# A change to a kernel

A Trainium2 kernel in raw Bass. Each change is traced through the code before it is run; then its result is given, and at the end why.

## The inputs

From the reference program:

~~~python
D_MODEL = 1024
BATCH = 1
SEQ = 1024
DEPTH = 1
D_POOL = D_MODEL
POOL_WINDOWS = (2, 4, 8, 16)
POOL_GROUPS = len(POOL_WINDOWS)
POOL_GROUP_WIDTH = D_POOL // POOL_GROUPS
D_SSM = D_MODEL
SSM_GROUP = 16
SSM_GROUPS = D_SSM // SSM_GROUP
SSM_STATE = 64
DT_MIN = 1e-3
DT_MAX = 1e-1
RMS_EPS = 1e-6
IN_SPLITS = (D_POOL, 2 * D_POOL, 2 * D_POOL + D_SSM, 2 * D_POOL + 2 * D_SSM,
             2 * D_POOL + 2 * D_SSM + D_MODEL)
IN_COLS = 2 * D_POOL + 2 * D_SSM + 2 * D_MODEL
kernel_name = 'hybrid_pool_s5_gated_block'
_drawn_inputs = setup_inputs
def setup_inputs(seed: int = 0) -> dict:
    key = jax.random.key(seed)
    ks = jax.random.split(key, 24)
    f32 = jnp.float32
    def nrm(k, shape, s):
        return jax.random.normal(k, shape, f32) * s
    G, P, H = SSM_GROUPS, SSM_STATE, SSM_GROUP
    n_idx = jnp.arange(P, dtype=f32)
    return {
        'x': nrm(ks[0], (BATCH, SEQ, D_MODEL), 1.0),
        'c': nrm(ks[1], (BATCH, D_MODEL), 1.0),
        'w_ada': nrm(ks[2], (DEPTH, D_MODEL, 3 * D_MODEL), 0.5 * D_MODEL ** -0.5),
        'b_ada': nrm(ks[3], (DEPTH, 3 * D_MODEL), 0.02),
        'norm_pre': 1.0 + nrm(ks[4], (DEPTH, D_MODEL), 0.02),
        'norm_post': 1.0 + nrm(ks[5], (DEPTH, D_MODEL), 0.02),
        'w_in': nrm(ks[6], (DEPTH, D_MODEL, IN_COLS), D_MODEL ** -0.5),
        'pool_w': nrm(ks[7], (DEPTH, POOL_GROUPS, POOL_GROUP_WIDTH, POOL_GROUP_WIDTH),
                      POOL_GROUP_WIDTH ** -0.5),
        'pool_scale': 1.0 + nrm(ks[8], (DEPTH, D_POOL), 0.02),
        'ssm_a_re': -0.5 + nrm(ks[9], (DEPTH, G, P), 0.01),
        'ssm_a_im': math.pi * n_idx + nrm(ks[10], (DEPTH, G, P), 0.01),
        'ssm_log_dt': jax.random.uniform(ks[11], (DEPTH, G), f32,
                                         math.log(DT_MIN), math.log(DT_MAX)),
        'ssm_b_re': nrm(ks[12], (DEPTH, G, P, H), (2 * H) ** -0.5),
        'ssm_b_im': nrm(ks[13], (DEPTH, G, P, H), (2 * H) ** -0.5),
        'ssm_c_re': nrm(ks[14], (DEPTH, G, H, P), P ** -0.5),
        'ssm_c_im': nrm(ks[15], (DEPTH, G, H, P), P ** -0.5),
        'ssm_d': nrm(ks[16], (DEPTH, G, H), 0.5),
        'glu_w': nrm(ks[17], (DEPTH, D_SSM, D_SSM), D_SSM ** -0.5),
        'glu_b': nrm(ks[18], (DEPTH, D_SSM), 0.02),
        'w_branch_pool': nrm(ks[19], (DEPTH, D_POOL, D_MODEL), D_POOL ** -0.5),
        'w_branch_ssm': nrm(ks[20], (DEPTH, D_SSM, D_MODEL), D_SSM ** -0.5),
        'w_out': nrm(ks[21], (DEPTH, D_MODEL, D_MODEL), D_MODEL ** -0.5),
    }
def setup_inputs(seed=0):
    import zlib
    import numpy as np
    out = dict(_drawn_inputs(seed))
    spreads = {}
    factors = {'norm_pre': 6.655,
     'norm_post': 22.46,
     'pool_scale': 25.821,
     'ssm_a_re': 64.0,
     'ssm_a_im': 43.256,
     'ssm_log_dt': 50.68,
     'ssm_b_re': 61.04,
     'ssm_b_im': 61.2,
     'ssm_c_re': 59.496,
     'ssm_c_im': 61.12,
     'glu_w': 6.216,
     'glu_b': 64.0}
    for name, (base, spread) in spreads.items():
        noise = np.random.default_rng([zlib.crc32(name.encode()), seed]).standard_normal(out[name].shape)
        drawn = base * np.exp(spread * noise) if base else spread * noise
        out[name] = __import__('jax').numpy.asarray(drawn.astype(out[name].dtype))
    for name, factor in factors.items():
        out[name] = (out[name] * factor).astype(out[name].dtype)
    return out
~~~

## The kernel

This version passes the check below. Parts that the changes do not touch are left out, as marked.

~~~python
from contextlib import ExitStack
import concourse.bass as bass
from concourse import mybir
from concourse.alu_op_type import AluOpType as ALU
ACT = mybir.ActivationFunctionType
F32 = mybir.dt.float32
F32R = mybir.dt.float32r
I32 = mybir.dt.int32
P = 128
D = 1024
KT = D // P
SEQ = 1024
CH = 8
# ... lines 14 to 16 left out
SG = 16
NS = 64
GB = P // SG
# ... lines 20 to 30 left out
for a in range(0, KT, 2):
    HOST += [("gp", a), ("bp", a), ("gp", a + 1), ("ga", a), ("ga", a + 1), ("bp", a + 1)]
# ... lines 33 to 38 left out
NP = len(PAIRS)
FILL = {0: [("zs", 7)], 2: [("zp", 4)], 4: [("zp", 5)], 6: [("zp", 6)], 7: [("zp", 7)]}
USES, JOBS = list(FIRST), list(FIRST)
for m in range(KT):
    USES += [("up", m)] + FILL.get(m, [])
    JOBS += [("up", m)] + ([("pp", m - 2), ("pp", m - 1)] if m in (2, 4, 6) else []) + FILL.get(m, [])
JOBS += [("pp", 6), ("pp", 7)]
for a in range(0, KT, 2):
    JOBS += [("bp", a), ("bp", a + 1)]
USES += [("bp", n) for n in range(KT)]
# ... lines 49 to 53 left out
USE = {u: p for p, u in enumerate(USES)}
# ... lines 55 to 59 left out
P1, P2, P6, P5, P3, P4, P7 = range(7)
S_ORDER = []
for j in range(NP):
    S_ORDER += [(j, P1), (j, P2)] + ([(j - 1, P4), (j - 1, P3)] if j else []) + [(j, P6), (j, P5), (j, P7)]
# ... lines 64 to 66 left out
for j in range(NP):
    now, then = [(j, P5), (j, P3)] if j else [], [(j, P7), (j, P4)] if j else []
    W_ORDER += now + ([(j + 1, P1), (j + 1, P2)] if j + 1 < NP else []) + then + ([(j + 1, P6)] if j + 1 < NP else [])
# ... lines 70 to 76 left out
CHUNK_AT, n = {}, 0
for j in range(NP - 1):
    for place in ("a",) if j in (0, NP - 2) else ("a", "b"):
        CHUNK_AT[j, place] = CHUNKS[n]
# ... lines 81 to 108 left out
def build(nc, x, c_d, cols_d, consts_d, a_re_d, a_im_d, log_dt_d, bc_d, w_ada_d, wstream_d, pool_d, w_out_d, out):
    ctx = ExitStack()
    with ctx:
# ... lines 112 to 183 left out
        v = ssm("v", [P, GB, CH, SG])
        vt = ssm("vt", [P, GB, CH, SG])
        win_new = at("win_new", [P, GB, P], p1[0])
        cos_p = ssm("cos_p", [P, GB, NC])
        wout_new = at("wout_new", [P, GB, CH, SG], p1[0])
# ... lines 189 to 191 left out
        bc = ssm("bc", [P, 5, GB, SG])
# ... lines 193 to 196 left out
        ks = ssm("ks", [P, GB, SG])
        dk = ssm("dk", [P, GB, SG])
# ... lines 199 to 205 left out
        wout = ssm("wout", [P, GB, CH, SG])
        taps = ssm("taps", [P, GB, CH, SG])
# ... lines 208 to 220 left out
        vta = ssm("vta", [P, GB, CH, SG])
# ... lines 222 to 237 left out
        eye_c = at("eye_c", [P, GB, P + SG], cur[0])
# ... lines 239 to 254 left out
        def bank_of(j, i):
            if i in (P5, P3):
# ... lines 257 to 260 left out
        turned = [(psa, HALF * (g // 3) + (P + SG) * (g % 3)) for g in range(6)] + [(psb, (P + SG) * g) for g in range(2)]
# ... lines 262 to 270 left out
        k_d = scratch("k_d", [KT, SG, GB, CH, SG])
# ... lines 272 to 297 left out
        dve_step, pool_step = sem("dve_step"), sem("pool_step")
# ... lines 299 to 308 left out
        k_taken, k_ready, k_stored = sem("k_taken"), sem("k_ready"), sem("k_stored")
# ... lines 310 to 316 left out
        z_ready, z_used, sq_ready = sem("z_ready"), sem("z_used"), sem("sq_ready")
        y_done, y_taken, y_stored = sem("y_done"), sem("y_taken"), sem("y_stored")
# ... lines 319 to 536 left out
        def store_out(sp, t, n=0, part=slice(0, D)):
# ... lines 538 to 540 left out
        def _(sp):
# ... lines 542 to 548 left out
            def load_pair(j):
                if j == 0:
                    sp.wait_ge(mm_done, JOB[USES[2]] + 1)
                elif j == 1:
                    for s in range(2):
                        sp.wait_ge(raw_free[s], (len(FIRST) + 1 - s) // 2)
                elif j == 2:
# ... lines 556 to 597 left out
            def load_cf(b):
                sp.dma_start(cf[:, :, :], coef_d[b].rearrange("p (g f) -> p g f", f=CF)[:, :, 0:IO]).then_inc(coef_in, 16)
                sp.dma_start(bc[:, :, :, :], bc_d[b].rearrange("p (q g h) -> p q g h", q=5, h=SG)).then_inc(coef_in, 16)
# ... lines 601 to 604 left out
            def made(chunk):
                kind, b = chunk
                if kind == "cos":
                    sp.wait_ge(cos_ready, b + 1)
                    sp.dma_start(cos_d[b], (cos_p if b < LAST_TABLE else cos_pa)[:, :, :].rearrange("p g c -> p (g c)")).then_inc(cos_stored, 16)
                elif kind == "sin":
                    sp.wait_ge(sin_ready, b + 1)
                    sp.dma_start(sin_d[b], (sin_p if b < LAST_TABLE else sin_pa)[:, :, :].rearrange("p g c -> p (g c)")).then_inc(sin_stored, 16)
                    if b + 1 < LAST_TABLE:
                        load_cfp(b + 1)
                elif kind == "in":
                    sp.wait_ge(win_ready, b + 1)
                    sp.dma_start(win_d[b], win_new[:, :, :].rearrange("p g q -> p (g q)")).then_inc(win_stored, 16)
                else:
                    sp.wait_ge(wout_ready, b + 1)
# ... lines 620 to 628 stand in the diff
                if kind == "us":
                    sp.wait_ge(c11_done, j + 1)
                    sp.wait_ge(c22_done, j + 1)
                    sp.wait_ge(c12_done, j + 1)
                else:
                    sp.wait_ge(func_done, 2 * (j - 3))
                sp.dma_start(pair_d[kind][a], gt[j % 2][:, :]).then_inc(pair_stored[j % 2], 16)
                sp.dma_start(pair_d[kind][a + 1], rt[j % 2][:, :]).then_inc(pair_stored[j % 2], 16)
            load_pair(1)
            sp.wait_ge(coef_stored, 16)
            load_cf(0)
            load_cfp(0)
            store_gs(7)
            sp.wait_ge(job_out[slot(("zs", 0))], evicted(("zs", 0)))
            sp.dma_start(zs_d[0], gt[0][:, :]).then_inc(zs_stored, 16)
            for j in range(NP):
                if (j - 1, "b") in CHUNK_AT:
                    made(CHUNK_AT[j - 1, "b"])
                if (j, "a") in CHUNK_AT:
                    made(CHUNK_AT[j, "a"])
                if j + 2 < NP:
                    load_pair(j + 2)
                if j == NP - 1:
                    pair_read(NP - 2)
                    sp.wait_ge(win_stored, 16 * KT)
                    sp.wait_ge(wout_stored, 16 * KT)
                    sp.wait_ge(cos_stored, 16 * LAST_TABLE)
                    sp.wait_ge(sin_stored, 16 * LAST_TABLE)
                    sp.wait_ge(a_done, KT)
                    for k in range(4):
                        sp.dma_start(b12[:, k, :], b12_d[k]).then_inc(b12_in, 16)
                    for p in (len(FIRST), len(FIRST) + 1):
# ... lines 661 to 666 stand in the diff
                src = u_d[b].rearrange("(g h) (t c) -> t h g c", h=SG, t=CH)
                for t in range(CH):
                    sp.dma_start(u_in[b % 2][SG * t:SG * t + SG, :, :], src[t]).then_inc(u_loaded[b % 2], 16)
            def load_wout(b):
                sp.dma_start(wout[:, :, :, :].rearrange("p g t h -> p (g t h)"), wout_d[b]).then_inc(wout_in, 16)
            def load_taps(b):
                for t in range(CH):
                    sp.dma_start(taps[SG * t:SG * t + SG, :, 0:CH - t, :], k_d[b][:, :, t:CH, :]).then_inc(taps_in, 16)
            def load_tables(b):
                src = slice(NS * (b % 2), NS * (b % 2) + NS)
                for dst, table in ((cos_t[b % 2], cos_d[b // 2]), (sin_t[b % 2], sin_d[b // 2])):
                    for r in range(2):
                        sp.dma_start(dst[NS * r:NS * r + NS, :, :].rearrange("p g c -> p (g c)"), table[src]).then_inc(tables_in[b % 2], 16)
            def load_pw(i):
# ... lines 681 to 690 left out
            load_w(USE["up", 0] + 2)
            load_w(USE["up", 0] + 3)
# ... lines 693 to 697 left out
            for m in range(KT):
# ... lines 699 to 708 left out
                load_w(USE["up", m] + 4)
# ... lines 710 to 715 left out
                if m + 2 < KT:
                    sp.wait_ge(cos_stored, 16 * (m // 2 + 2))
                    sp.wait_ge(sin_stored, 16 * (m // 2 + 2))
                    sp.wait_ge(sq_ready, m + 1)
# ... lines 720 to 723 left out
                for u in FILL.get(m, ()):
                    if u != ("zp", 7):
                        load_w(USE[u] + 4)
# ... lines 727 to 730 left out
                if n >= 2:
                    sp.wait_ge(yz_done, n - 1)
                sp.dma_start(zs_t[n % 2][:, :], zs_d[n]).then_inc(zs_in[n % 2], 16)
            def load_y(w):
                sp.wait_ge(y_stored, 16 * CH * (2 * w + 2))
                for n in (2 * w, 2 * w + 1):
                    sp.dma_start(y_raw[:, n, :], y_d[n]).then_inc(y_loaded[w], 16)
            p = USE["bp", 0]
            for s in range(2):
                sp.wait_ge(pair_stored[s], 32 * ((NP - 1 - s) // 2))
            sp.wait_ge(job_out[slot(("pp", 7))], evicted(("pp", 7)))
            sp.wait_ge(in_lo_done, 3)
            load_gp(0)
            sp.dma_start(silu_row[:, :], c_d).then_inc(c_in, 16)
# ... lines 745 to 750 stand in the diff
            for n in range(KT):
                sp.wait_ge(job_out[slot(("bp", n))], evicted(("bp", n)))
                if n + 1 < KT:
                    load_gp(n + 1)
                load_w(p + n + 4)
                sp.dma_start(m1_d[n], rt[n % 2][:, :]).then_inc(m1_stored[n % 2], 16)
                if n + 1 < 4:
                    load_y(n + 1)
                if n + 1 < KT:
                    load_zs(n + 1)
            for p in range(USE["bp", 0] + KT + 4, USE["bs", 3]):
                load_w(p)
                if p == USE["bp", 0] + KT + 6:
                    for n in range(2):
# ... lines 765 to 775 left out
            for n in range(KT):
# ... lines 777 to 779 left out
                if n + 3 < KT:
                    load_w(USE["bs", n + 3])
# ... lines 782 to 800 left out
        def _(act):
            fn = nc.scalar.activation
            def split_hi(p):
                act.wait_ge(raw_in[p % 2], 16 * (p // 2) + 16)
                if p != 2 and previous(p) is not None:
                    act.wait_ge(mm_done, previous(p) + 1)
                fn((wx_hi if p == 2 else w_hi[p % 2])[:, :, :], raw[p % 2][:, :, :], ACT.Copy).then_inc(hi_done, 1)
# ... lines 808 to 840 left out
            split_hi(0)
# ... lines 842 to 845 left out
            split_hi(1)
# ... lines 847 to 850 left out
            for k in range(2, KT):
# ... lines 852 to 855 left out
                if k == 2:
                    split_hi(2)
# ... lines 858 to 869 left out
            for n in range(KT):
# ... lines 871 to 875 left out
                if n + 2 < len(FIRST):
                    split_hi(n + 2)
# ... lines 878 to 884 left out
            def from_sum(i):
                return {P5: 0, P6: 1, P3: 2, P7: 3}.get(i)
            def pair_high(j, i):
                o = 7 * j + i
                s = from_sum(i)
                if s is None:
                    act.wait_ge(pair_in[j % 2], 32 * (j // 2) + 32)
                    if j == 0:
                        act.wait_ge(coef_stored, 16)
                else:
                    act.wait_ge(pair_sum, 4 * j + s + 1)
                if o >= RING:
                    act.wait_ge(st_done, S_POS[divmod(o - RING, 7)] + 1)
                elif o >= 4:
                    act.wait_ge(mm_done, JOB[FIRST[-1 if o < 6 else -2]] + 1)
                u = pair_weights(j)
                src = {P1: u[:, 0, 0:4, :], P2: u[:, 0, 4:8, :], P4: u[:, 1, 4:8, :]}.get(i)
                if src is None:
                    src = r_f[o % RING // 4][:, o % 4, :].rearrange("p (k m) -> p k m", m=P)
                fn(r_hi[o % RING // 4][:, o % 4, :].rearrange("p (k m) -> p k m", m=P), src, ACT.Copy).then_inc(pair_hi, 1)
            def copy_p1(j):
                act.wait_ge(pair_stored[j % 2], 32 * (j // 2))
                if j == 0:
                    act.wait_ge(zs_stored, 16)
                if j == 1:
                    act.wait_ge(gs_stored[1], 16 * 4)
                act.wait_ge(st_done, S_POS[j, P1] + 1)
                fn(gt[j % 2][:, 0:HALF], bank_of(j, P1), ACT.Copy).then_inc(p1_copied, 1)
            def copy_u2(j):
                act.wait_ge(st_done, S_POS[j, P6] + 1)
                fn(gt[j % 2][:, HALF:D], bank_of(j, P6), ACT.Copy).then_inc(u2_copied, 1)
            def copy_p5(j):
                act.wait_ge(st_done, S_POS[j, P5] + 1)
                fn(rt[j % 2][:, HALF:D], bank_of(j, P5), ACT.Copy).then_inc(p5_copied, 1)
            def pair_func(j):
                return {"us": (ACT.Copy, 1.0), "gp": (ACT.Tanh, 0.5)}.get(PAIRS[j][0], (ACT.Silu, 1.0))
# ... lines 921 to 929 left out
            def func_c11_c12(j):
                if PAIRS[j][0] != "us":
                    func, scale = pair_func(j)
                    act.wait_ge(c11_done, j + 1)
                    act.wait_ge(c12_done, j + 1)
                    fn(gt[j % 2][:, :], gt[j % 2][:, :], func, scale=scale).then_inc(func_done, 1)
            def prep_out(chunk):
                if chunk is None or chunk[0] != "in":
                    return
                b = chunk[1]
                act.wait_ge(a_done, b + 1)
                act.wait_ge(cos_stored, 16)
                act.wait_ge(win_stored, 16 * b)
                six = psa[:, :].rearrange("p (a n) -> p a n", a=2)[:, :, 0:3 * (P + SG)].rearrange("p a (g n) -> p a g n", g=3)
                two_ = psb[:, 0:2 * (P + SG)].rearrange("p (g n) -> p g n", g=2)
                fn(win_new[:, 0:6, :].rearrange("p (a g) q -> p a g q", a=2), six[:, :, :, 0:P], ACT.Copy)
                fn(win_new[:, 6:GB, :], two_[:, :, 0:P], ACT.Copy).then_inc(win_ready, 1)
                act.wait_ge(k_stored, 16 * CH * b)
                fn(ks[:, 0:6, :].rearrange("p (a g) h -> p a g h", a=2), six[:, :, :, P:P + SG], ACT.Copy)
                fn(ks[:, 6:GB, :], two_[:, :, P:P + SG], ACT.Copy).then_inc(k_taken, 1)
            t_high(2)
# ... lines 951 to 984 stand in the diff
                    split_hi(USE["up", 0])
                copy_p5(j)
                if more:
                    pair_high(j + 1, P6)
            func_c22(NP - 1)
            split_hi(USE["up", 0] + 1)
            c21(NP - 1)
            func_c11_c12(NP - 1)
            def swap_x(m):
                act.wait_ge(x_done, m + 1)
                act.wait_ge(sq_ready, m)
                sw2 = sw[:, :, :].rearrange("p g c -> p (g c)")
                fn(sw2[0:NS, :], psa[NS:P, :], ACT.Copy)
                fn(sw2[NS:P, :], psa[0:NS, :], ACT.Copy, scale=-1.0).then_inc(swapped, 1)
            def swap_z(m):
                act.wait_ge(z_ready, m + 1)
                fn(sw[0:NS, :, :], st[NS:P, :, :], ACT.Copy)
                fn(sw[NS:P, :, :], st[0:NS, :, :], ACT.Copy, scale=-1.0).then_inc(swapped, 1)
            def y_out(m):
                act.wait_ge(y_done, m + 1)
                act.wait_ge(y_stored, 16 * CH * m)
                fn(y_act[:, :, :].rearrange("p g c -> p (g c)"), psb[:, :], ACT.Gelu_apprx_tanh).then_inc(y_taken, 1)
            def store_y(m):
                act.wait_ge(y_taken, m + 1)
                dst = y_d[m].rearrange("(g h) (t c) -> t h g c", h=SG, t=CH)
                for r in range(CH):
                    act.dma_start(dst[CH - 1 - r], y_act[SG * r:SG * r + SG, :, :]).then_inc(y_stored, 16)
            def pool_high(m):
                i = m // 2
                act.wait_ge(pooled, m + 1)
                if i and m % 2 == 0:
                    act.wait_ge(mm_done, JOB["pp", m - 1] + 1)
                fn(pool_hi[:, m % 2, :].rearrange("p (t c) -> p t c", c=NC), by_residue(pb if i % 2 == 0 else pa),
                   ACT.Copy).then_inc(pool_hi_done, 1)
            act.wait_ge(st_done, len(S_ORDER))
            act.wait_ge(pads_ready, 4)
            for m in range(KT):
                i = m // 2
                if m:
                    act.wait_ge(pooled, m)
# ... lines 1025 to 1033 stand in the diff
                    act.wait_ge(pw_in, 16 * i + 16)
# ... lines 1035 to 1042 stand in the diff
                        act.wait_ge(sin_ready, LAST_TABLE + 1)
                    elif u == ("zp", 4):
                        act.wait_ge(cos_stored, 16 * (LAST_TABLE + 1))
                        act.wait_ge(sin_stored, 16 * (LAST_TABLE + 1))
                    elif u == ("zp", 6):
                        act.wait_ge(zs_stored, 32)
                    elif u == ("zp", 7):
                        act.wait_ge(pooled, KT)
                    evac(u, dst, ACT.Silu)
                    if u != ("zp", 7):
                        split_hi(USE[u] + 2)
# ... lines 1054 to 1066 stand in the diff
            following = [("bp", n) for n in range(2, KT)] + [("gl", 0), ("gl", 1)]
            act.wait_ge(c_in, 32)
            act.wait_ge(y_taken, KT)
            fn(psb[:, :], silu_row[:, :], ACT.Silu).then_inc(silu_ready, 1)
            for i, u in enumerate(following):
                if i:
                    split_hi(USE[u])
                if i < 4:
                    act.wait_ge(y_loaded[i], 32)
                    act.wait_ge(y_stored, 16 * CH * KT)
                    for n in (2 * i, 2 * i + 1):
                        fn(y_hi[:, n, :], y_raw[:, n, :], ACT.Copy).then_inc(in_hi_done, 1)
            for n in range(KT):
                act.wait_ge(yz_done, KT)
                act.wait_ge(job_out[slot(("bp", 7))], evicted(("bp", 7)))
# ... lines 1082 to 1084 left out
                split_hi(USE[("gl", n + 2) if n + 2 < KT else ("bs", n + 2 - KT)])
# ... lines 1086 to 1093 left out
            for n in range(KT - 1):
                if n < KT - 2:
                    split_hi(USE["bs", n] + 2)
# ... lines 1097 to 1121 left out
        def _(dve):
# ... lines 1123 to 1208 left out
            def t_low(k):
                dve.wait_ge(t_hi_done, k + 1)
                tt(t_lo[:, k, :, :], t_f[:, k, :, :], t_hi[:, k, :, :].bitcast(F32), ALU.subtract).then_inc(t_done, 1)
# ... lines 1212 to 1219 left out
            t_low(0)
            t_sums(2)
            t_low(1)
# ... lines 1223 to 1234 left out
            def cosines(e):
# ... lines 1236 to 1239 left out
                elif e == 2:
# ... lines 1241 to 1246 left out
            def sines(e):
                if e == 1:
                    dve.wait_ge(wout_stored, 16 * KT)
                elif e == 2:
# ... lines 1251 to 1256 left out
            def in_weights(b):
# ... lines 1258 to 1261 left out
                did(tt(vt4, bcast(cf[:, :, 8:16], 3, SG), bcast(bc[:, 1, :, :], 2, CH), ALU.mult))
                did(ts(eye_c[:, :, P:P + SG], bc[:, 2, :, :], sign, None, ALU.mult))
                do(tt(v[:, :, :, :], bcast(cf[:, :, 0:8], 3, SG), bcast(bc[:, 0, :, :], 2, CH), ALU.mult))
                tt(v[:, :, :, :], v[:, :, :, :], vt4, ALU.add).then_inc(v_ready, 1)
            def out_weights(b):
# ... lines 1267 to 1270 left out
                did(tt(dk[96:P, :, :], bc[96:P, 4, :, :], dmask[96:P, :].unsqueeze(1).broadcast_to((32, GB, SG)),
                       ALU.mult))
                did(tt(vt4, bcast(cf[:, :, 24:32], 3, SG), bcast(bc[:, 3, :, :], 2, CH), ALU.mult))
                do(tt(w, bcast(cf[:, :, 16:24], 3, SG), bcast(bc[:, 2, :, :], 2, CH), ALU.mult))
                tt(w, w, vt4, ALU.add).then_inc(wout_ready, 1)
            def first_tap(chunk):
                if chunk is None or chunk[0] != "out":
                    return
                b = chunk[1]
                dve.wait_ge(k_taken, b + 1)
                tt(ks[96:P, :, :], ks[96:P, :, :], dk[96:P, :, :], ALU.add).then_inc(k_ready, 1)
            def prepare(chunk):
                if chunk is not None:
                    {"cos": cosines, "sin": sines, "in": in_weights, "out": out_weights}[chunk[0]](chunk[1])
# ... lines 1285 to 1289 left out
            def pair_slot(j, i):
# ... lines 1291 to 1293 left out
                elif o >= 4:
                    dve.wait_ge(mm_done, JOB[FIRST[-1 if o < 6 else -2]] + 1)
            def sum1(j):
                dve.wait_ge(pair_in[j % 2], 32 * (j // 2) + 32)
                pair_slot(j, P5)
                tt(ring_lo(j, P5)[0], quarter(j, 1, 0), quarter(j, 1, 4), ALU.add).then_inc(pair_sum, 1)
            def sum2(j):
                pair_slot(j, P6)
                dve.wait_ge(pair_sum, 4 * j + 1)
                tt(ring_lo(j, P6)[0], ring_lo(j, P5)[0], quarter(j, 0, 0), ALU.subtract).then_inc(pair_sum, 1)
            def sum4(j):
                pair_slot(j, P3)
                dve.wait_ge(pair_sum, 4 * j + 2)
                tt(ring_lo(j, P3)[0], quarter(j, 0, 4), ring_lo(j, P6)[0], ALU.subtract).then_inc(pair_sum, 1)
            def sum3(j):
                pair_slot(j, P7)
                tt(ring_lo(j, P7)[0], quarter(j, 0, 0), quarter(j, 1, 0), ALU.subtract).then_inc(pair_sum, 1)
            def pair_low(j, i):
                dve.wait_ge(pair_hi, W_POS[j, i] + 1)
                full, lo, hi = ring_lo(j, i)
                src = {P1: (0, 0), P2: (0, 4), P4: (1, 4)}.get(i)
                if src is not None:
                    full = quarter(j, *src)
                tt(lo, full, hi.bitcast(F32), ALU.subtract).then_inc(pair_lo, 1)
            def c22(j):
                dve.wait_ge(st_done, S_POS[j, P7] + 1)
                dve.wait_ge(p5_copied, j + 1)
                tt(rt[j % 2][:, HALF:D], rt[j % 2][:, HALF:D], bank_of(j, P7), ALU.add).then_inc(c22_done, 1)
            def c11(j):
                dve.wait_ge(st_done, S_POS[j, P2] + 1)
                dve.wait_ge(p1_copied, j + 1)
                tt(gt[j % 2][:, 0:HALF], gt[j % 2][:, 0:HALF], bank_of(j, P2), ALU.add).then_inc(c11_done, 1)
            def c12(j):
                dve.wait_ge(st_done, S_POS[j, P3] + 1)
                dve.wait_ge(u2_copied, j + 1)
                tt(gt[j % 2][:, HALF:D], gt[j % 2][:, HALF:D], bank_of(j, P3), ALU.add).then_inc(c12_done, 1)
            pair_low(0, P1)
            pair_low(0, P2)
# ... lines 1332 to 1339 stand in the diff
            sum3(0)
            pair_low(0, P7)
            for j in range(NP):
                more = j + 1 < NP
                if j:
# ... lines 1345 to 1355 stand in the diff
                    pair_low(j, P7)
                    c12(j - 1)
                    pair_low(j, P4)
                first_tap(CHUNK_AT.get((j, "a")))
                prepare(CHUNK_AT.get((j, "b")))
                if more:
                    sum1(j + 1)
                    sum2(j + 1)
                    sum4(j + 1)
                    pair_low(j + 1, P6)
                else:
                    dve.wait_ge(b12_hi, 1)
                    tt(bop[:, 1, 1, :, :], b12[:, :, :], bop[:, 1, 0, :, :].bitcast(F32), ALU.subtract).then_inc(b12_lo, 1)
            split_lo(USE["up", 0])
            c22(NP - 1)
            split_lo(USE["up", 0] + 1)
            c12(NP - 1)
            dve.wait_ge(k_stored, 16 * CH * KT)
            nc.vector.memset(taps[:, :, :, :], 0.0).then_inc(taps_zero, 1)
            dve.wait_ge(st_done, len(S_ORDER))
            nc.vector.memset(sq[:, :, 0:1], 0.0).then_inc(pads_ready, 1)
            for z in (pu, pa, pb):
                nc.vector.memset(z[:, 0:PAD], 0.0).then_inc(pads_ready, 1)
            dve.wait_ge(pads_ready, 4)
            flat = lambda a: a[:, :, :].rearrange("p g c -> p (g c)")
            def rotate_in(m):
                dve.wait_ge(tables_in[m % 2], 64 * (m // 2) + 64)
                dve.wait_ge(swapped, 2 * m + 1)
                did(tt(flat(sw), flat(sw), flat(sin_t[m % 2]), ALU.mult))
                tt(flat(st), psa[:, :], flat(cos_t[m % 2]), ALU.mult).then_inc(x_taken, 1)
# ... lines 1386 to 1391 stand in the diff
                    if g < GB - 1:
                        did(ins)
                ins.then_inc(z_ready, 1)
            def rotate_out(m):
                dve.wait_ge(swapped, 2 * m + 2)
                dve.wait_ge(y_done, m)
                did(tt(flat(sw), flat(sw), flat(sin_t[m % 2]), ALU.mult))
                tt(flat(st), flat(st), flat(cos_t[m % 2]), ALU.mult).then_inc(z_used, 1)
                dve.wait_ge(z_used, m + 1)
                steps.landed()
                tt(sq[:, :, 1:NC], st[:, :, 0:NC - 1], sw[:, :, 0:NC - 1], ALU.subtract).then_inc(sq_ready, 1)
            def pooled_in(m):
                return pb if m // 2 % 2 == 0 else pa
            def pooling(m):
# ... lines 1406 to 1410 left out
                for l in range(i + 1):
                    d = 1 << l
                    do(tt(o[:, PAD:], s[:, PAD:], s[:, PAD - d:PAD - d + SEQ], ALU.add))
                    s, o = o, (pb if o is pa else pa)
# ... lines 1415 to 1423 left out
            def yp_out(n):
                dve.wait_ge(mm_done, JOB["pp", n] + 1)
                if n < 4:
                    dve.wait_ge(func_done, 2 * (n // 2 + 1 + NP - 6))
                    dve.wait_ge(c21_done, NP - 1 + n // 2)
                else:
                    dve.wait_ge(job_out[slot(("zp", n))], evicted(("zp", n)))
                stt(zp_t[n], ps[slot(("pp", n))][:, :], pscale[:, n:n + 1], zp_t[n],
                    ALU.mult, ALU.mult).then_inc(job_out[slot(("pp", n))], 1)
            def pool_weights_low(i):
                dve.wait_ge(pw_hi_done, i + 1)
                tt(pw_lo[:, :, :], pw_raw[:, :, :], pw_hi[:, :, :].bitcast(F32), ALU.subtract).then_inc(pw_ready, 1)
            for m in range(KT):
                i, even = m // 2, m % 2 == 0
                if even and m:
                    yp_out(m - 2)
                if m == 0:
                    cosines(LAST_TABLE)
                    sines(LAST_TABLE)
                pooling(m)
                if even and m:
                    yp_out(m - 1)
                split_lo(USE["up", m] + 2)
                if m == KT - 1:
# ... lines 1448 to 1453 stand in the diff
                for u in FILL.get(m, ()):
                    if u != ("zp", 7):
                        split_lo(USE[u] + 2)
                if m < KT - 1:
                    rotate_out(m)
# ... lines 1459 to 1472 stand in the diff
                if n >= 2:
                    dve.wait_ge(m1_stored[n % 2], 16 * (n // 2))
                stt(rt[n % 2][:, :], gt[0][:, :], 1.0, ps[slot(("bp", n))][:, :], ALU.add, ALU.mult).then_inc(job_out[slot(("bp", n))], 1)
            def gate_sum(n):
                p = USE["ga", n]
                dve.wait_ge(raw_in[p % 2], 16 * (p // 2) + 16)
                if n:
                    dve.wait_ge(gate_taken, n)
                stt(psa[:, :], raw[p % 2][:, :, :].rearrange("p k m -> p (k m)"), 1.0, psb[:, :], ALU.mult, ALU.mult,
                    accum_out=mod_acc[:, n % 2:n % 2 + 1]).then_inc(raw_free[p % 2], 1)
                dve.wait_ge(raw_free[p % 2], p // 2 + 1)
                stt(gate_col[:, n:n + 1], mod_acc[:, n % 2:n % 2 + 1], b_ada[:, n + 16:n + 17],
                    npost[:, n:n + 1], ALU.add, ALU.mult).then_inc(gate_taken, 1)
            def y_low(n):
                dve.wait_ge(in_hi_done, KT + n + 1)
                tt(y_lo[:, n, :], y_raw[:, n, :], y_hi[:, n, :].bitcast(F32), ALU.subtract).then_inc(in_lo_done, 1)
            def yz(n):
                dve.wait_ge(zs_in[n % 2], 16 * (n // 2) + 16)
                dve.wait_ge(in_lo_done, KT + n + 1)
# ... lines 1492 to 1497 stand in the diff
                if n:
                    yz(n - 1)
                m1_out(n)
            split_lo(USE["gl", 1])
            yz(KT - 1)
            dve.wait_ge(yz_done, KT)
            for n in range(KT):
                if n == 0:
                    dve.wait_ge(silu_ready, 2)
                gate_sum(n)
                dve.wait_ge(job_out[slot(("gl", n))], evicted(("gl", n)))
                stt(y_raw[:, n, :], gt[n % 2][:, :], 1.0, y_raw[:, n, :], ALU.add, ALU.mult).then_inc(gated, 1)
                split_lo(USE[("gl", n + 2) if n + 2 < KT else ("bs", n + 2 - KT)])
                dve.wait_ge(in_hi_done, 2 * KT + n + 1)
# ... lines 1512 to 1533 left out
            for n in range(KT):
                if n < KT - 2:
                    split_lo(USE["bs", n] + 2)
# ... lines 1537 to 1567 left out
        @block.tensor
        def _(pe):
            mm = nc.tensor.matmul
            h = tuple(lambda k, f, q=q: bop[:, 2 * (k // 4) + f, q, k % 4, :] for q in range(2))
            def plain(hi, lo):
                return tuple(lambda k, f, x=x: x[:, k, f * HALF:f * HALF + HALF] for x in (hi, lo))
            def k_step(u, k, x_hi, x_lo, order=range(KT)):
                p = USE[u]
                hi, lo = (wx_hi, wx_lo) if p == 2 else (w_hi[p % 2], w_lo[p % 2])
                for q, (a, b) in enumerate(((hi, x_hi), (hi, x_lo), (lo, x_hi))):
                    for f in range(2):
                        last = mm(ps[slot(u)][:, f * HALF:f * HALF + HALF], a[:, k, :], b(k, f),
                                  start=k == order[0] and q == 0, stop=k == order[-1] and q == 2)
                return last
            def begin(u):
# ... lines 1583 to 1591 stand in the diff
                last.then_inc(mm_done, 1)
            def transposed(k, tiles):
                if k >= 4:
                    pe.wait_ge(xt_taken, 5 if k == 7 else k - 3)
                for t in tiles:
                    if k == XT_ORDER[0]:
                        pe.wait_ge(x_scaled, t + 1)
                    last = mm(xt[k][:, t * P:t * P + P], x_tok[:, t, k * P:k * P + P], diag[:, t, :],
                              start=True, stop=True)
                if CH - 1 in tiles:
                    last.then_inc(xt_done, 1)
            def step(n, k):
                u = ("gs", n)
                if k == 0:
                    begin(u)
                    if n == 1:
                        pe.wait_ge(h_ready, 2)
                    elif n == 2:
# ... lines 1610 to 1622 left out
            for k in range(1, KT):
# ... lines 1624 to 1627 left out
                for k3 in third.get(k, ()):
                    step(2, k3)
            for u in FIRST[3:]:
                product(u, h)
            def part_a(chunk):
                if chunk is None or chunk[0] != "in":
                    return
                b = chunk[1]
# ... lines 1636 to 1640 left out
                for g in range(GB):
                    vg = v[:, g, :, :].rearrange("p j h -> p (j h)")
                    bank, at_ = turned[g]
                    last = mm(bank[:, at_:at_ + P + SG], vg, eye_c[:, g, :], start=True, stop=True)
                last.then_inc(a_done, 1)
            def half_product(j, i):
                o = 7 * j + i
                pe.wait_ge(pair_lo, W_POS[j, i] + 1)
                if i == P1:
                    if j == 1:
                        pe.wait_ge(c11_done, 1)
                    elif j:
                        pe.wait_ge(c21_done, j - 1)
                elif i == P2:
# ... lines 1655 to 1658 left out
                elif i == P6:
                    pe.wait_ge(p1_copied, j + 1)
                elif i == P5:
# ... lines 1662 to 1665 left out
                elif i == P7:
                    pe.wait_ge(u2_copied, j + 1)
                elif i == P4:
# ... lines 1669 to 1672 left out
                adds = i in (P6, P7, P4, P3)
                wide_b = {P1: 0, P2: 2, P3: 3}.get(i)
                for k in range(4):
                    if wide_b is None:
                        n = {P5: 0, P6: 1, P7: 2, P4: 3}[i]
# ... lines 1678 to 1686 left out
            for j in range(NP):
                half_product(j, P1)
# ... lines 1689 to 1691 left out
                part_a(CHUNK_AT.get((j - 1, "b")))
# ... lines 1693 to 1695 left out
                part_a(CHUNK_AT.get((j, "a")))
                half_product(j, P6)
                half_product(j, P5)
                half_product(j, P7)
# ... lines 1700 to 1712 left out
            def part_b(m):
                pe.wait_ge(win_in, 16 * m + 16)
                pe.wait_ge(u_loaded[m % 2], 16 * CH * (m // 2) + 16 * CH)
                pe.wait_ge(x_taken, m)
                for g in range(GB):
                    last = mm(psa[:, g * P:g * P + P], win[:, g, :], u_in[m % 2][:, g, :], start=True, stop=True)
                last.then_inc(x_done, 1)
            def part_c(m):
                pe.wait_ge(sq_ready, m + 1)
                pe.wait_ge(wout_in, 16 * m + 16)
                pe.wait_ge(taps_in, 16 * CH * m + 16 * CH)
                pe.wait_ge(y_taken, m)
                if m == 0:
                    pe.wait_ge(c21_done, NP)
                for g in range(GB):
                    mm(psb[:, g * P:g * P + P], taps[:, g, :, :].rearrange("p r h -> p (r h)"), u_in[m % 2][:, g, :],
                       start=True, stop=False)
                    last = mm(psb[:, g * P:g * P + P], wout[:, g, :, :].rearrange("p r h -> p (r h)"), sq[:, g, :],
                              start=False, stop=True)
                last.then_inc(y_done, 1)
            def pool_product(n):
                u = ("pp", n)
                q = n % 2
                pe.wait_ge(job_out[slot(u)], evicted(u) - 1)
                for k in range(2):
                    for p, (a, b) in enumerate(((pw_hi, pool_hi), (pw_hi, pool_lo), (pw_lo, pool_hi))):
                        for f in range(2):
                            last = mm(ps[slot(u)][:, f * HALF:f * HALF + HALF], a[:, 2 * q + k, :],
                                      b[:, k, f * HALF:f * HALF + HALF],
                                      start=k == 0 and p == 0, stop=k == 1 and p == 2)
                last.then_inc(mm_done, 1)
            def pool_pair_ready(i):
                pe.wait_ge(pw_ready, i + 1)
                pe.wait_ge(pool_lo_done, 2 * i + 2)
            pe.wait_ge(k_taken, KT)
            for m in range(KT):
# ... lines 1749 to 1774 stand in the diff
            for n in range(KT):
                product(("bs", n), h, 2 * KT if n == 0 else None)
            def out_tile(t, k, f, first, final):
                for q, (a, b) in enumerate(((m_hi, wo_hi[k]), (m_hi, wo_lo[:, k, :]), (m_lo, wo_hi[k]))):
                    ins = mm(ps[slot(("out", t))][:, f * HALF:f * HALF + HALF], a[:, k, t * P:t * P + P],
                             b[:, f * HALF:f * HALF + HALF], start=first and q == 0, stop=final and q == 2)
                return ins
            for t in range(CH):
                pe.wait_ge(job_out[slot(("out", t))], evicted(("out", t)) - 1)
                if t < CH - 1:
                    for k in range(KT):
                        if t == 0:
                            pe.wait_ge(m_lo_done, k + 1)
                            pe.wait_ge(in_lo_done, 3 * KT + k + 1)
# ... lines 1789 to 1796 left out
def kernel(x, c, w_ada, b_ada, norm_pre, norm_post, w_in, pool_w, pool_scale,
# ... lines 1798 to 1837 left out
    for h in range(SG):
        consts[P - SG + h, 213 + h] = 1.0
# ... lines 1840 to 1843 left out
    d_all = np.broadcast_to(np.asarray(ssm_d[0]), (P, G, SG))
    bcs = np.stack([stack(b_re, b_im), stack(b_im, b_re), stack(c_re, c_im), stack(c_im, c_re), d_all], 1)
    bcs = bcs.reshape(P, 5, KT, GB * SG).transpose(2, 0, 1, 3).reshape(KT, P, 5 * GB * SG)
# ... lines 1847 to 1860 left out
~~~

## The check

Each version is built for the chip and then run in the instruction-level simulator with its race detector on. The run must end, and the outputs must be finite and agree with the reference within bounds. A version can fail by a data race, a semaphore race, a deadlock, NaN or inf, wrong values, a read of memory that it has not written, or a refusal by the build. The simulator fills memory that was never written with NaN and refuses most reads of bytes that still belong to an earlier tile.

## Change 1, to the kernel above

~~~diff
--- before.py
+++ after.py
@@ -620,9 +620,13 @@
                     sp.dma_start(wout_d[b], wout_new[:, :, :, :].rearrange("p g t h -> p (g t h)")).then_inc(wout_stored, 16)
                     if b + 1 < KT:
                         load_cf(b + 1)
-                    sp.wait_ge(k_ready, b + 1)
-                    for j in range(CH):
-                        sp.dma_start(k_d[b][:, :, j, :], ks[SG * j:SG * j + SG, :, :]).then_inc(k_stored, 16)
+            def made_taps(chunk):
+                if chunk is None or chunk[0] != "out":
+                    return
+                b = chunk[1]
+                sp.wait_ge(k_ready, b + 1)
+                for j in range(CH):
+                    sp.dma_start(k_d[b][:, :, j, :], ks[SG * j:SG * j + SG, :, :]).then_inc(k_stored, 16)
             def store_pair(j):
                 kind, a = PAIRS[j]
                 sp.wait_ge(c21_done, j + 1)
@@ -661,6 +665,7 @@
                         sp.dma_start(raw[p % 2][:, :, :], wstream_d[HOST.index(USES[p])]).then_inc(raw_in[p % 2], 16)
                 if j and PAIRS[j - 1][0] != "zp":
                     store_pair(j - 1)
+                made_taps(CHUNK_AT.get((j, "a")))
             def load_win(b):
                 sp.dma_start(win[:, :, :].rearrange("p g q -> p (g q)"), win_d[b]).then_inc(win_in, 16)
             def load_u(b):
@@ -745,6 +750,7 @@
             load_w(p + 3)
             sp.wait_ge(in_lo_done, KT)
             sp.wait_ge(zs_stored, 32)
+            sp.wait_ge(sq_ready, KT)
             load_y(0)
             sp.wait_ge(silu_ready, 2)
             load_zs(0)
@@ -951,34 +957,35 @@
             pair_high(0, P1)
             pair_high(0, P2)
             t_high(3)
+            pair_high(0, P6)
+            pair_high(0, P5)
             act.wait_ge(gs_stored[0], 16 * 4)
             evac(("zs", 0), gt[0][:, :], ACT.Silu)
-            pair_high(0, P6)
-            pair_high(0, P5)
             pair_high(0, P3)
             pair_high(0, P4)
-            pair_high(0, P7)
             for j in range(NP):
                 more = j + 1 < NP
                 if j:
                     pair_high(j, P5)
                     pair_high(j, P3)
                     func_c22(j - 1)
+                copy_p1(j)
+                if j == 0:
+                    pair_high(j, P7)
                 if more:
                     pair_high(j + 1, P1)
-                copy_p1(j)
-                if more:
                     pair_high(j + 1, P2)
                 prep_out(CHUNK_AT.get((j - 1, "b")))
                 if j:
                     c21(j - 1)
                     pair_high(j, P7)
                     pair_high(j, P4)
-                    func_c11_c12(j - 1)
                 if not more:
                     act.wait_ge(b12_in, 16 * 4)
                     fn(bop[:, 1, 0, :, :], b12[:, :, :], ACT.Copy).then_inc(b12_hi, 1)
                 copy_u2(j)
+                if j:
+                    func_c11_c12(j - 1)
                 prep_out(CHUNK_AT.get((j, "a")))
                 if not more:
                     act.wait_ge(st_done, S_POS[j, P5] + 1)
@@ -1025,9 +1032,11 @@
                 evac(("up", m), by_residue(pu), ACT.Copy)
                 split_hi(USE["up", m] + 2)
                 swap_x(m)
-                if m:
+                if m and m < KT - 1:
                     y_out(m - 1)
                 pool_high(m)
+                if m and m < KT - 1:
+                    store_y(m - 1)
                 if m < KT - 1:
                     swap_z(m)
                 if m % 2 == 0:
@@ -1035,8 +1044,6 @@
                     if i:
                         act.wait_ge(mm_done, JOB["pp", m - 1] + 1)
                     fn(pw_hi[:, :, :], pw_raw[:, :, :], ACT.Copy).then_inc(pw_hi_done, 1)
-                if m:
-                    store_y(m - 1)
                 for u in FILL.get(m, ()):
                     dst = zs_last if u[0] == "zs" else zp_t[u[1]]
                     if u == ("zs", 7):
@@ -1054,13 +1061,14 @@
             def in_high(n):
                 act.wait_ge(job_out[slot(("pp", n))], evicted(("pp", n)))
                 fn(hb(0, n), halves(zp_t[n]), ACT.Copy).then_inc(in_hi_done, 1)
-            for n in range(6):
+            for n in range(KT):
                 in_high(n)
-                if n == 1:
-                    swap_z(KT - 1)
-            split_hi(USE["bp", 1])
-            for n in range(6, KT):
-                in_high(n)
+                if n == 2:
+                    y_out(KT - 2)
+                if n == 6:
+                    split_hi(USE["bp", 1])
+            store_y(KT - 2)
+            swap_z(KT - 1)
             split_hi(USE["bp", 2])
             y_out(KT - 1)
             store_y(KT - 1)
@@ -1332,8 +1340,8 @@
             dve.wait_ge(coef_stored, 16)
             sum1(0)
             sum2(0)
+            t_low(2)
             sum4(0)
-            t_low(2)
             t_low(3)
             for i in (P6, P5, P3, P4):
                 pair_low(0, i)
@@ -1345,11 +1353,10 @@
                     c22(j - 1)
                     pair_low(j, P5)
                     pair_low(j, P3)
-                if more:
-                    pair_low(j + 1, P1)
                 prepare(CHUNK_AT.get((j, "a")))
                 c11(j)
                 if more:
+                    pair_low(j + 1, P1)
                     pair_low(j + 1, P2)
                 if j:
                     sum3(j)
@@ -1386,6 +1393,7 @@
                 dve.wait_ge(x_taken, m + 1)
                 steps.landed()
                 do(tt(flat(st), flat(st), flat(sw), ALU.add))
+            def scans(m):
                 for g in range(GB):
                     ins = nc.vector.tensor_tensor_scan(st[:, g, :], r8[:, m, g:g + 1].broadcast_to((P, NC)),
                                                        st[:, g, :], 0.0, ALU.mult, ALU.add)
@@ -1448,6 +1456,7 @@
                     pool_low(m)
                 rotate_in(m)
                 if m < KT - 1:
+                    scans(m)
                     pool_low(m)
                 if even:
                     pool_weights_low(i)
@@ -1459,14 +1468,12 @@
             def in_low(n):
                 dve.wait_ge(in_hi_done, n + 1)
                 tt(hb(1, n), halves(zp_t[n]), hb(0, n).bitcast(F32), ALU.subtract).then_inc(in_lo_done, 1)
-            for n in range(2):
+            for n in range(KT):
                 in_low(n)
-            yp_out(6)
-            in_low(2)
-            yp_out(7)
-            for n in range(3, KT):
-                in_low(n)
-            rotate_out(KT - 1)
+                if n == 1:
+                    yp_out(6)
+                elif n == 3:
+                    yp_out(7)
             def m1_out(n):
                 dve.wait_ge(gp_in, 16 * n + 16)
                 dve.wait_ge(mm_done, JOB["bp", n] + 1)
@@ -1492,6 +1499,9 @@
                 stt(y_raw[:, n, :], zs_t[n % 2][:, :], 0.5, y_raw[:, n, :], ALU.mult, ALU.mult).then_inc(yz_done, 1)
             for n in range(KT):
                 split_lo(USE[("bp", n + 1) if n + 1 < KT else ("gl", 0)])
+                if n == 0:
+                    scans(KT - 1)
+                    rotate_out(KT - 1)
                 if n in range(1, 5):
                     y_low(2 * n - 2)
                     y_low(2 * n - 1)
@@ -1583,9 +1593,11 @@
                 pe.wait_ge(raw_free[USE[u] % 2], USE[u] // 2 + 1)
                 if evicted(u) > 1:
                     pe.wait_ge(job_out[slot(u)], evicted(u) - 1)
-            def product(u, xs, split=None):
+            def product(u, xs, split=None, between=None):
                 begin(u)
                 for k in range(KT):
+                    if between is not None and k == 6:
+                        between()
                     if split is not None:
                         pe.wait_ge(in_lo_done, split + k + 1)
                     last = k_step(u, k, *xs)
@@ -1749,26 +1761,24 @@
                 even = m % 2 == 0
                 if m:
                     product(("up", m), h)
+                part_b(m)
                 if even and m:
                     pool_pair_ready(m // 2 - 1)
                     pool_product(m - 2)
-                part_b(m)
-                if even and m:
                     pool_product(m - 1)
-                if m:
+                if m and m < KT - 1:
                     part_c(m - 1)
                 if m == 0:
                     pe.wait_ge(c11_done, NP)
                     pe.wait_ge(c12_done, NP)
                 for u in FILL.get(m, ()):
                     product(u, h)
+            part_c(KT - 2)
             pool_pair_ready(3)
             pool_product(6)
             pool_product(7)
             for n in range(KT):
-                product(("bp", n), h, 0 if n == 0 else None)
-                if n == 0:
-                    part_c(KT - 1)
+                product(("bp", n), h, 0 if n == 0 else None, between=(lambda: part_c(KT - 1)) if n == 1 else None)
             y = plain(y_hi, y_lo)
             for n in range(KT):
                 product(("gl", n), y, KT if n == 0 else None)
~~~

### Trace

1. The diff, hunk by hunk.
 - SP: `made_taps(chunk)` takes over the `k_ready` wait and the eight `ks` to `k_d` stores, and runs after `store_pair(j - 1)`. A `sq_ready >= KT` wait is added before `load_y(0)`.
 - ACT pairs: `(0,P6)` and `(0,P5)` move before the `zs 0` evacuation and `(0,P7)` after `copy_p1(0)`. `pair_high(j+1,P1)` moves behind `copy_p1(j)`, and `func_c11_c12(j-1)` behind `copy_u2(j)`.
 - ACT main loop: `store_y(m-1)` comes before `swap_z(m)`. `y_out(6)`, `store_y(6)` and `swap_z(7)` move to the tail.
 - DVE: `t_low(2)` moves before `sum4(0)`, and `pair_low(j+1,P1)` after `c11(j)`. `scans` is split out, with `scans(7)` and `rotate_out(7)` after the split of `bp 1`. `yp_out(7)` moves behind `in_low(3)`.
 - PE: `part_b(m)` comes before both pool products, `part_c(6)` after `zp 7`, and `part_c(7)` inside `bp 1` at k = 6.

2. Can `made_taps` miss a chunk? Only `(j,"a")` is passed, but `first_tap`, which increments `k_ready`, is also called only for `(j,"a")`. Each wait therefore has its increment. `ks` cannot be overwritten early: ACT waits `k_stored, 16 * CH * b` before copying a new `ks`. The next batch of eight stores needs `k_ready` b+1, which follows that wait, so batches never share the count.

3. Can the later store close a cycle? SP trip j waits for `store_pair(j-1)`, so for `func_c11_c12(j-1)` in ACT trip j. ACT's `prep_out` for the next "in" chunk at `(j,"b")` runs in trip j+1 and needs `k_stored` from SP trip j. For an "in" at `(j,"a")`, the preceding "out" is at trip j-1 or earlier. Both point backwards. `load_pair(j+2)` no longer stands behind `k_ready`; its own waits are left out, though trips without an "out" chunk already lacked that cover.

4. Start of the pair ring. The order of `pair_high` on ACT is P1, P2, P6, P5, P3, P4, P7, then (1,P1), (1,P2). This is unchanged, so `W_POS` counts hold. P6 has o=2 and P5 o=3, both below 4, so neither needs the `mm_done` wait. They need `pair_sum` 2 and 1, from `sum2(0)` and `sum1(0)`, issued before `t_low(2)`. `t_low(2)` needs `t_high(2)`, earlier on ACT.

5. Does P7 behind `copy_p1(0)` deadlock? `copy_p1(0)` needs `zs_stored` 16 and `st_done` 1. The store follows the evacuation, which is earlier on ACT. PE's (0,P1) needs `pair_lo` 1, the first low. DVE's `pair_low(0,P7)` blocks until then, with P1 to P4 already issued. No cycle.

6. Middle trip j=3. ACT: (3,P5), (3,P3), `func_c22(2)`, `copy_p1(3)`, (4,P1), (4,P2), `c21(2)`, (3,P7), (3,P4), `copy_u2(3)`, `func_c11_c12(2)`. DVE: `c22(2)`, lows (3,P5), (3,P3), chunk, `c11(3)`, lows (4,P1), (4,P2), (3,P7), `c12(2)`, (3,P4). The order matches `W_ORDER`.
 `copy_p1(3)` needs `pair_stored[1]` 32, the store of pair 1 in SP trip 2, which needs `func_c11_c12(1)` in ACT trip 2. `copy_u2(3)` needs PE's (3,P6), behind (2,P4) and (2,P3), whose highs and lows came a trip earlier. `func_c11_c12(2)` could touch only `gt[0]`, while `copy_u2(3)` writes `gt[1]`. Nothing closes on itself.

7. Main loop, m=2. PE: `up 2`, `part_b(2)`, `pp 0`, `pp 1`. This keeps the `JOBS` order, since `part_b` does not increment `mm_done`. DVE now holds `yp_out(0)`, ahead of `pooling(2)`, until `part_b(2)` has issued. Does `part_b(2)` need `pooling(2)`? It needs `win_in`, `u_loaded[0]` and `x_taken` 2. `u_in[0]` comes from `u_d` through `load_u(2)`, not from ACT's evacuation of `up 2`; the SP lines of the reload are left out. `load_w(up+4)` depends on a split behind `yp_out(1)`, and `pp 1` already stood after `part_b(2)`, so that edge is old.

8. ACT m=2: `y_out(1)` needs `part_c(1)`, whose `sq_ready` 2 came from the previous trip. `pool_high(2)` waits for `pp 1`, ahead of `part_c(1)` on PE. `store_y(1)` then needs only its own `y_taken` 2. Each `y_out(m)` waits for all `16 * CH * m` stores, so `y_stored` is exact for each later `load_y`.

9. Last trip, m=7. `y_out(5)` ran at m=6, giving `y_taken` 6. PE does `up 7`, `part_b(7)`, `zp 7`, `part_c(6)`, `pp 6`, `pp 7`. `part_c(6)` needs `sq_ready` 7 from `rotate_out(6)` and `y_taken` 6: both present. ACT reaches `y_out(6)` after `in_high(2)`, which rests on old evacuations. `in_high(6)` needs `yp_out(6)`, behind only `in_low(0..1)`; `yp_out(7)` is behind `in_low(3)`, and `in_high(3)` follows `y_out(6)`. All are reachable.

10. `scans(7)`: `rotate_in(7)` needs `swapped` 15, that is 14 from seven trips plus `swap_x(7)`. DVE then does `in_low(0..7)` and the `bp 1` split, for which ACT's `split_hi` follows `in_high(6)`. `scans(7)` gives `z_ready` 8, `swap_z(7)` makes `swapped` 16, and `rotate_out(7)` needs 16 and `y_done` 7. `sq` is thus not overwritten while `part_c(6)` reads it. `st` and `sw` are untouched in between by any printed line.

11. `part_c(7)` inside `bp 1`: `sq_ready` 8 is issued by DVE before `m1_out(0)`, and `y_taken` 7 by ACT before `swap_z(7)`. The `bp 2` split waits only for `bp 0`. `y_low(0)` at n=1 needs silu, `y_out(7)` and `part_c(7)`, all now free to run. Accumulation: `bp 1` writes its `ps` slot and `part_c` writes `psb`. The Trainium skill's PSUM page says a start clears only its own bank's bits, so the open group keeps its partial sum.

12. Longer lifetimes. `scans(7)` reads `r8` and `st` later than before. `load_y(0)` now waits `sq_ready` 8, covering `y_raw` and everything derived from it. `load_gp(0)` and `silu_row` wait for `yp_out(7)` but not for `scans(7)`. They already ran beside `rotate_out(7)`, so they cannot share `st`, `sw` or the tables; whether one covers `r8` is in left-out lines. `zp_t[7]` may now be evacuated beside `part_c(6)`; its address is left out too.

13. Weighing: every printed wait has an earlier reachable increment, and job and ring order match their tables. The riskiest access is the late `scans(7)` and `rotate_out(7)` against reused memory, closed for `y_raw` by `sp.wait_ge(sq_ready, KT)`. What remains is a hidden overlap of addresses, which would be a race. The forecast is a pass.

Verdict before the run: it passes the check (chance of passing: 77 in 100).

### Result

The version passed the check. It also gave the right result on a Trainium2 chip.

## Why change 1 passed

A near version failed with a data race:

~~~text
RaceCondition: Single-core race (core 0)
READ(sin_t1_124) without proper synchronization with prior op WRITE(y_raw_90) that updates y_loaded0 to 16, but this READ only waited on y_loaded0 >= 0. The prior op is SDMA packets on HWDGE queue of SP (qSPDynamicHW) engines 0,1,2,3,4,5,6,7,8,9,10,11,12,13,14,15 (#417 on engine 0).
Prior Instruction I-781 :  SP DMACopy wait:S[y_stored]>=256 out=[dt.float32@y_raw_90_set:[[8192, 128], [1, 1024]]] in=[dt.float32@y_d_set:[[1024, 128], [1, 1024]]] queue=qSPDynamicHW mode=Copy oob_is_err=True cce_op=AluOpType.bypass single_packet=False ant_dge_precooked=True  update:S[y_loaded0]+=16
[cut]
~~~

From that version to this one:

~~~diff
--- before.py
+++ after.py
@@ -751,4 +751,5 @@
             sp.wait_ge(in_lo_done, KT)
             sp.wait_ge(zs_stored, 32)
+            sp.wait_ge(sq_ready, KT)
             load_y(0)
             sp.wait_ge(silu_ready, 2)
~~~

The easiest place to break is the late `rotate_out(KT - 1)`. Its first multiply reads `sin_t[1]`, and the message shows that `y_raw` shares bytes with `sin_t1_124`. The near version's race pairs that READ with I-781, a `y_raw` load waiting only for `y_stored>=256`, which is `load_y(0)`. The message does not name the reader. It is very likely `rotate_out(7)`, since `rotate_in(7)` precedes `in_low(7)` on the DVE and SP already waits `in_lo_done` 8.

The earlier kernel also ran `rotate_out(7)` after `in_low(7)`, but before the split of `("bp", 1)`. SP's `load_w(p + 3)` refills the same raw slot (equal parity), so it likely waited for that split and covered the rotation. The body of `load_w` is left out. The change puts `scans(KT - 1)` and `rotate_out(KT - 1)` behind the split, so that cover is gone.

`sp.wait_ge(sq_ready, KT)` restores it. The eighth increment is on the subtract that follows the `z_used` wait and `steps.landed()`, hence after both table reads. It makes no cycle: `rotate_out(7)` needs `swapped` 16 and `y_done` 7, neither of which needs `load_y(0)`. The deciding rule, that a write into reused bytes must be ordered after their last read, comes from the message and the code.

The trace in hindsight. The forecast was right. Steps 12 and 13 decided it by naming `sp.wait_ge(sq_ready, KT)` as the cover for `y_raw`. They did not identify the tables as the shared bytes, nor the old route through `load_w(p + 3)`. Step 11 is false in "waits only for `bp 0`": `split_hi` also waits `raw_in`, and `previous` is left out. Step 6 is false in that the store of pair 1 "needs `func_c11_c12(1)`": for a "us" pair `store_pair` waits for `c21_done`, `c11_done`, `c22_done` and `c12_done`, and `func_c11_c12` does nothing; for any other kind its `func_done` wait at j = 1 would be for -4. Step 3 is too broad for the same reason: its "so for `func_c11_c12(j-1)`" does not hold for "us" pairs, nor for "zp" pairs, whose `store_pair` is skipped. Neither slip closes a cycle, since the waits that do apply also point backwards. Step 1 is false in that `swap_z(7)` moves to the tail: it already stood there, after `in_high(1)`, and only moves later within it. The other numbers recount correctly, `swapped` 15 then 16 and `y_taken` 6 then 7 among them. Steps 3, 7 and 12 rested partly on left-out lines: the waits of `load_pair`, the reload of `u`, and the addresses of `r8` and `zp_t[7]`. The pass settles those doubts for this version in the simulator, and the chip run gave right values.

To carry over. When a late read moves past an instruction on its own engine, check whether another queue's wait on that instruction was what kept a reload of shared bytes behind the read, and which semaphore now covers it.
